# A change to a kernel

A Trainium2 kernel in raw Bass. Each change is traced through the code before it is run; then its result is given, and at the end why.

## The inputs

From the reference program:

~~~python
D_MODEL = 1024
BATCH = 1
SEQ = 512
DEPTH = 1
SB_HEADS = 16
SB_HEAD_DIM = 64
SB_WIDTH = SB_HEADS * SB_HEAD_DIM
RET_HEADS = 4
RET_QK_DIM = 256
RET_V_DIM = 2 * RET_QK_DIM
RET_QK_WIDTH = RET_HEADS * RET_QK_DIM
RET_V_WIDTH = RET_HEADS * RET_V_DIM
N_BRANCH = 2
BLOCK = 128
D_FF = -(-8 * D_MODEL // (3 * 256)) * 256
ROPE_BASE = 10000.0
EPS = 1e-6
N_MOD = 6
IN_SPLITS = (SB_WIDTH, 2 * SB_WIDTH, 3 * SB_WIDTH,
             3 * SB_WIDTH + RET_QK_WIDTH,
             3 * SB_WIDTH + 2 * RET_QK_WIDTH,
             3 * SB_WIDTH + 2 * RET_QK_WIDTH + RET_V_WIDTH,
             3 * SB_WIDTH + 2 * RET_QK_WIDTH + 2 * RET_V_WIDTH)
IN_WIDTH = 3 * SB_WIDTH + 2 * RET_QK_WIDTH + 2 * RET_V_WIDTH + N_BRANCH * D_MODEL
MEM_LEN = 256
MIX_WIDTH = D_MODEL
GDN_HEADS = 4
GDN_HEAD_DIM = 128
GDN_WIDTH = GDN_HEADS * GDN_HEAD_DIM
CFM_WIDTH = MIX_WIDTH - GDN_WIDTH
GDN_SHORT_CONV = 4
CHUNK = 64
CFM_KERNEL = 31
XATTN_HEADS = 4
D_FF_2 = 2816
FFN_CONV = 3
def setup_inputs(seed=0):
    out = dict(first_inputs(seed))
    for name, value in second_inputs(seed + 1).items():
        if name != "x":
            out[name + "_2"] = value
    return out
def setup_inputs(seed=0):
    import zlib
    import numpy as np
    out = dict(_drawn_inputs(seed))
    spreads = {}
    factors = {'g_norm1': 3.233,
     'b_branch': 8.0,
     'g_norm2': 3.221,
     'cfm_ln_b_2': 4.643,
     'ffn_conv_b_2': 3.966,
     'cfm_dw_b_2': 2.728}
    for name, (base, spread) in spreads.items():
        noise = np.random.default_rng([zlib.crc32(name.encode()), seed]).standard_normal(out[name].shape)
        drawn = base * np.exp(spread * noise) if base else spread * noise
        out[name] = jnp.asarray(drawn.astype(out[name].dtype))
    for name, factor in factors.items():
        out[name] = (out[name] * factor).astype(out[name].dtype)
    return out
~~~

## The kernel

This version passes the check below. Parts that the changes do not touch are left out, as marked.

~~~python
from contextlib import ExitStack, contextmanager
import numpy as np
import concourse.bass as bass
from concourse import mybir
F32 = mybir.dt.float32
F32R = mybir.dt.float32r
BF16 = mybir.dt.bfloat16
ALU = mybir.AluOpType
ACT = mybir.ActivationFunctionType
AX = mybir.AxisListType
P = 128
D = 1024
KT = D // P
T = 512
NB = T // P
EPS = 1e-6
UNIT = 1024
RING = 4
AHEAD = RING - 1
# ... lines 20 to 23 left out
RET_VT = 4
D_FF = 2816
FT = D_FF // P
N_MOD = 6
NEG = -1e30
MEM = 256
GDN_H = 4
CONV_G = 4
CONV_C = 31
CONV_F = 3
XH = 4
CFM_T = 4
CFM_SHARED = 9
DVE_TAPS = [(0, j) for j in range(7)] + [(3, j) for j in range(CFM_SHARED)] + [(0, j) for j in range(7, CONV_C)]
POOL_TAPS = [(n, j) for n in (1, 2, 3) for j in range(CFM_SHARED if n == 3 else 0, CONV_C)]
EARLY_POOL = 2
TN_TAPS, LATE_TAPS = 8, 42
X_MIX = 32
TRI_AT = (0, 512, 1024, 896)
TRI_W = tuple(T - P * j for j in range(NB))
TRI = sum(TRI_W)
TRI_ORDER = (0, 1, 3, 2)
class At:
# ... lines 47 to 61 left out
    def own(self, ins):
        ins.then_inc(self.sem, 1)
        self.at = self.at + 1
        self.eng.wait_ge(self.sem, self.at.val())
    def next(self, n=1):
        self.at = self.at + n
        self.eng.wait_ge(self.sem, self.at.val())
# ... lines 69 to 81 left out
PHASES = [
    ("sb_v", 8), ("sb_qk", 16), ("sb_out", 16), ("ret", 64), ("merge", 8), ("out", 8),
    ("ff_in", 44), ("ff_out", 24),
# ... lines 85 to 91 stand in the diff
LEVELS = 7
# ... lines 93 to 104 left out
U0, N_UNITS = starts(PHASES)
T0, _ = starts(TILES)
# ... lines 107 to 119 left out
    small = np.concatenate([
        np.ones((P, P)), s == t,
        -(s >= t).astype(f),
        (s < t).astype(f),
        (s <= t).astype(f),
    ], axis=1).astype(f)
# ... lines 126 to 129 left out
def build_program(nc, dram):
    ctx = ExitStack()
    with ctx:
# ... lines 133 to 147 left out
        x_at = at[0]
        x_hi = fixed("x_hi", (P, KT, T), F32R)
        x_lo = fixed("x_lo", (P, KT, T), F32R)
        cols = fixed("cols", (P, N_COLS))
        small = fixed("small", (P, N_SMALL))
# ... lines 153 to 156 left out
        eps = fixed("eps", (P, 2))
        two_sums = fixed("two_sums", (P, KT + 1))
# ... lines 159 to 165 left out
        rcol = fixed("rcol", (P, 32))
        spare = fixed("spare", (P, T))
        rs_sb = spare[:]
        norm_at = at[0]
        sqacc = fixed("sqacc", (P, T))
        sqt = fixed("sqt", (P, T))
        tn = fixed("tn", (P, 2, T))
        over = at[0]
        def overlay(start, *specs):
            out, o = [], start
            for name, shape, dt in specs:
                t, o = put(name, shape, dt, where=o)
                out.append(t)
            assert o <= nc.sbuf_usable_end, (specs, o - nc.sbuf_usable_end)
            return out, o
        gate_t = tn
        (ada0, adac0), _ = overlay(over, ("ada0", (P, 4, UNIT), F32), ("adac0", (P, 2, UNIT), F32))
# ... lines 183 to 199 left out
        (orh, orl, angles, adac, ada1), _ = overlay(
            o2, ("orh", (P, RET_VT, T), F32R), ("orl", (P, RET_VT, T), F32R),
            ("angles", (P, 2 * T), F32), ("adac", (P, UNIT), F32), ("ada1", (P, UNIT), F32))
        cos, sin = angles[:, 0:T], angles[:, T:2 * T]
        (m_hi,), _ = overlay(over, ("m_hi", (P, KT, T), F32R))
        (m_lo, mt), _ = overlay(o2, ("m_lo", (P, KT, T), F32R), ("mt", (P, 2, T), F32))
        (ht, h_hi, h_lo), _ = overlay(
            over, ("ht", (P, 2, T), F32), ("h_hi", (P, FT, T), F32R), ("h_lo", (P, FT, T), F32R))
        (qkvf, sgate, cfin, cfy, gb, gbt, egr, kb, kdec, bt, dect, xt3, gcols), _ = overlay(
            over, ("qkvf", (P, 12, T), F32), ("sgate", (P, GDN_H, T), F32), ("cfin", (P, CFM_T, T + CONV_C - 1), F32),
            ("cfy", (P, CFM_T, T), F32), ("gb", (P, T), F32), ("gbt", (P, NB, 36), F32), ("egr", (P, GDN_H, T), F32),
            ("kb", (P, GDN_H * T), F32), ("kdec", (P, GDN_H * T), F32), ("bt", (P, NB, T), F32), ("dect", (P, NB, T), F32),
            ("xt3", (P, T), F32), ("gcols", (P, 4, 16), F32))
        kf, vf, qf = qkvf[:, 0:4, :], qkvf[:, 4:8, :], qkvf[:, 8:12, :]
# ... lines 214 to 221 stand in the diff
        def product(m):
            return [sqacc[:], sqt[:], tn[:, 0, :], tn[:, 1, :], late[:, 0, :], late[:, 1, :], late[:, 2, :],
# ... lines 224 to 231 stand in the diff
            ("px", (P, 2, NB, MEM), F32), ("pxt", (P, 2, 2 * T), F32), ("xcols", (P, 2, 3, NB), F32))
        (xo_hi, xo_lo, yv_o), _ = overlay(over, ("xo_hi", (P, KT, T), F32R), ("xo_lo", (P, KT, T), F32R),
                                          ("yv_o", (P, KT, T), F32))
        msq = qx[:, 0:4, :].rearrange("p k n -> p (k n)")
        ht2 = sqt
        (g_hi, g_lo), _ = overlay(over, ("g_hi", (P, FT, T), F32R), ("g_lo", (P, FT, T), F32R))
        (yv2,), _ = overlay(x_at, ("yv2", (P, KT, T), F32))
        acc = ctx.enter_context(nc.psum_tensor("acc", [P, 2 * T], F32))
        aux = ctx.enter_context(nc.psum_tensor("aux", [P, 6 * T], F32))
        rs = aux[:, 5 * T:6 * T]
        def bank(t):
            b = t.slot(2)
            return acc[:, b * T:(b + 1) * T]
# ... lines 245 to 247 left out
        hi_ready, lo_ready, unit_used = sem("hi_ready"), sem("lo_ready"), sem("unit_used")
        acc_free = [sem("acc_free0"), sem("acc_free1")]
        S = {n: sem(n) for n in (
# ... lines 251 to 257 left out
            "log_a_ready", "prob_ready", "qk_hi_ready", "qk_ready", "vp_ready", "tile_done", "osb_hi_ready", "osb_ready",
# ... lines 259 to 265 stand in the diff
            "xz_done", "x_upd", "x_new", "qk_done", "at_ready", "wt_done", "nwt_ready", "vnew_done", "vnew_ready", "o_done",
            "o_ready", "s_done", "s_ready", "qe_ready", "cf_pool", "cf_dve", "cfsum_done", "cfc_ready", "cfsq_ready",
# ... lines 268 to 276 left out
        def _(sp_):
            def load(u):
                s = u.slot(RING)
                if u.i is not None or u.c >= RING:
                    sp_.wait_ge(lo_ready, (u + (1 - RING)).val())
# ... lines 282 to 302 left out
            sp_.wait_ge(S["osb_ready"], PAIRS)
            sp_.dma_start(angles[:], dram["tables"][:, 0:2 * T]).then_inc(S["tables_loaded"], 16)
            load_units(U0["sb_out"] + 4, U0["ret"])
            with sp_.Fori(0, RET_H) as i:
                for j in range(16):
                    if 6 <= j < 14:
                        n = At(2 * KT + j - 6, i, 8)
                        sp_.wait_ge(S["ada_used"], n.val())
# ... lines 311 to 313 left out
                    if j == 3:
                        sp_.wait_ge(S["decay_free"], i + 1)
                        sp_.dma_start(decay[:], dram["tables"][:, bass.ds(i * T + 2 * T, T)]
                                      ).then_inc(S["decay_loaded"], 16)
            rest = U0["ret"] + 64
            load_units(rest, U0["mix_out"] + 4)
            sp_.wait_ge(S["gdn_over"], 1)
            sp_.wait_ge(S["x_ready"], X_MIX)
            sp_.dma_start(memf[:], dram["mem"]).then_inc(S["mem_loaded"], 16)
            load_units(U0["mix_out"] + 4, NU)
            for k in range(KT):
                sp_.wait_ge(S["resid_ready"], k + 1)
                sp_.dma_start(dram["out"][:, k, :], resid[:, k, :]).then_inc(S["stored"], 16)
            sp_.wait_ge(S["stored"], 16 * KT)
        @block.gpsimd
        def _(pool):
# ... lines 330 to 375 left out
            pool.sem_inc(S["cf_pool"], 1)
# ... lines 377 to 390 left out
        def _(act):
            step = Count(act, S["act_step"])
            own = {n: Count(act, S[n]) for n in S}
            def f(out, in_, func=ACT.Copy, **kw):
                return nc.scalar.activation(out, in_, func, **kw)
            def split_hi(u):
                if u.i is None and u.c >= NU:
                    return
                s = u.slot(RING)
                act.wait_ge(raw_loaded[s], (u.div(RING).val() + 1) * 16)
                if u.i is not None or u.c >= RING:
                    act.wait_ge(unit_used, (u + (1 - RING)).val())
                f(w_hi[s][:], raw[s][:]).then_inc(hi_ready, 1)
# ... lines 404 to 409 stand in the diff
                    own["norm_hi"].own(f(x_hi[:, k, :], tn[:, k % 2, :], ACT.Identity,
                                         bias=mod[:, shift * KT + k:shift * KT + k + 1]))
# ... lines 412 to 561 left out
            with loop(act, FT // 2, [(own["gate_ready"], 2), (own["hidden_f"], 2), (own["hidden_hi"], 2)]) as i:
                for n in range(2):
                    u, t = At(U0["ff_in"] + 2 * n, i, 4), At(2 * n)
                    split_hi(u + AHEAD)
                    act.wait_ge(unit_used, (u + 1).val())
# ... lines 567 to 573 left out
            for j in range(24):
# ... lines 575 to 589 stand in the diff
                nc.scalar.sem_inc(acc_free[t.slot(2)], 1)
            def flat(x):
                return x.rearrange("p k n -> p (k n)")
            taps, made = list(POOL_TAPS), [0]
            def cfm_taps(m):
                for _ in range(min(m, len(taps))):
# ... lines 596 to 599 left out
                    if j == 0:
                        own["tap_ready"].own(f(cfy[:, n, :], x, ACT.Identity, scale=w,
                                               bias=cols[:, C0["cfm_b"] + n:C0["cfm_b"] + n + 1]))
# ... lines 603 to 667 left out
            for c in range(NB):
                own["x_turned"].next()
                act.wait_ge(unit_used, U0["gdn_in"] + 28)
                own["x_first"].own(f(xm[:, c, :], aux[:, c * T:(c + 1) * T]))
            assert made[0] <= LATE_TAPS
            for j in range(25, 28):
# ... lines 674 to 719 stand in the diff
            for n in range(6, 8):
                split_hi(At(U0["mix_out"] + n + AHEAD))
            root(1.0 / D)
            for n in range(KT):
                u, t = At(U0["kv"] + n), At(T0["kv"] + n)
                split_hi(u + AHEAD)
                act.wait_ge(unit_used, (u + 1).val())
# ... lines 727 to 743 left out
            XSC = (KT // XH * P) ** -0.5
# ... lines 745 to 788 left out
        def _(dve):
# ... lines 790 to 798 left out
            def take_rs():
                own["rs_ready"].next()
                step.own(V.tensor_copy(rs_sb, rs))
# ... lines 802 to 810 left out
            ready.own(V.tensor_scalar(negone_r[:], sm["ones"], -1.0, None, ALU.mult))
# ... lines 812 to 819 left out
            def invert():
                own["root_ready"].next()
                own["recip_ready"].own(V.reciprocal(rcol[:, 0:NB], rcol[:, 0:NB]))
# ... lines 823 to 837 left out
                def low(k):
                    own["norm_hi"].next()
                    own["x_ready"].own(V.scalar_tensor_tensor(x_lo[:, k, :], tn[:, k % 2, :], shift[:, k:k + 1],
                                                              x_hi[:, k, :].bitcast(F32), ALU.add, ALU.subtract))
# ... lines 842 to 869 left out
                def low(h):
                    own["sp_hi_ready"].next()
                    own["sp_split"].own(V.tensor_tensor(sp_lo[h][:], sp[h][:], sp_hi[h][:].bitcast(F32), ALU.subtract))
# ... lines 873 to 1018 left out
            for n in range(KT):
# ... lines 1020 to 1022 left out
                else:
                    dve.wait_ge(unit_used, U0["ff_out"] + 12 * (n // 4 + 1))
# ... lines 1025 to 1031 left out
                elif not last:
# ... lines 1033 to 1036 left out
                    else:
                        V.tensor_tensor(sqacc[:], sqacc[:], sqt[:], ALU.add).then_inc(S["sq_ready"], 1)
                        own["sq_ready"].skip(2)
# ... lines 1040 to 1047 stand in the diff
                return x.rearrange("p (h n) -> p h n", h=GDN_H)
            def spread(x):
                return x.rearrange("p (h a) -> p h a", a=1).broadcast_to([P, GDN_H, P])
            def repeat(x):
                return x.rearrange("p (a n) -> p a n", a=1).broadcast_to([P, GDN_H, P])
            def flat(x):
                return x.rearrange("p k n -> p (k n)")
            norm_g = [param("norm_g", n * KT, KT) for n in range(6)]
            def next_residual(y, gain, x_gain):
                own["rs_ready"].next()
                def low(k):
                    own["norm_hi"].next()
                    own["x_ready"].own(V.scalar_tensor_tensor(x_lo[:, k, :], resid[:, k, :], x_gain[:, k:k + 1],
                                                              x_hi[:, k, :].bitcast(F32), ALU.mult, ALU.subtract))
# ... lines 1062 to 1074 left out
            def normed_residual(y, gain, x_gain):
# ... lines 1076 to 1082 left out
                def low(k):
                    own["norm_hi"].next()
                    own["x_ready"].own(V.tensor_tensor(x_lo[:, k, :], tn[:, k % 2, :], x_hi[:, k, :].bitcast(F32),
                                                       ALU.subtract))
# ... lines 1087 to 1093 left out
            own["nega_ready"].next()
# ... lines 1095 to 1101 stand in the diff
            def final_norm(k):
                r = resid[:, k, :]
                step.own(V.scalar_tensor_tensor(r, r, param("g_final", k), aux[:, 4 * T:5 * T], ALU.mult, ALU.mult))
            taps = list(DVE_TAPS)
            def cfm_taps(m):
                for _ in range(min(m, len(taps))):
                    n, j = taps.pop(0)
                    x, w, y = cfin[:, n, j:j + T], param("cfm_conv", n * CONV_C + j), cfy[:, n, :]
                    if j == 0:
                        step.own(V.tensor_scalar(y, x, w, param("cfm_b", n), ALU.mult, ALU.add))
                    else:
                        ins = V.scalar_tensor_tensor(y, x, w, y, ALU.mult, ALU.add)
                        (own["cf_dve"] if not taps or (n, j) == (3, CFM_SHARED - 1) else step).own(ins)
            def cfm_tile(n):
                t = t0 + CFM + 2 * n
                dve.wait_ge(unit_used, U0["gdn_in"] + CFM + 2 * n + 1)
# ... lines 1118 to 1122 left out
                    own["gbt_ready"].own(V.tensor_copy(
                        gbt[:], aux[:, 5 * T:6 * T].rearrange("p (c n) -> p c n", c=NB)[:, :, 0:36]))
# ... lines 1125 to 1127 left out
                    own["gb_ready"].own(V.tensor_scalar(gb[0:GDN_H, :], abx[0:GDN_H, :], nega[0:GDN_H, 0:1], None, ALU.mult))
# ... lines 1129 to 1139 left out
            own["gc_seen"].own(V.tensor_scalar(ngc[:], aux[:, 5 * T:5 * T + 16], -1.0, None, ALU.mult))
# ... lines 1141 to 1234 left out
            step.own(V.tensor_copy(egl.rearrange("p (c h) -> p h c", c=NB), egr[:, :, P - 1:T:P]))
# ... lines 1236 to 1242 stand in the diff
            for n in range(n_solve):
                if n + 1 < n_solve:
# ... lines 1245 to 1251 stand in the diff
                if n < n_solve - NB:
                    own["x_upd"].own(V.tensor_tensor(xm[:, c, :], xm[:, c, :], aux[:, (2 + b) * T:(3 + b) * T], ALU.subtract))
                else:
                    own["x_upd"].own(V.tensor_tensor(xt[c], xt[c], aux[:, (4 + b) * T:(5 + b) * T], ALU.subtract))
# ... lines 1256 to 1305 stand in the diff
                free(t)
                step.own(V.tensor_tensor(sqt[:], dst, dst, ALU.mult))
                step.own(V.tensor_tensor(sqacc[:], sqacc[:], sqt[:], ALU.add))
            def end_squares():
# ... lines 1310 to 1328 stand in the diff
            invert()
            next_residual(yv, norm_g[1], norm_g[2])
            for n in range(KT):
                dve.wait_ge(unit_used, U0["xq"] + n + 1)
# ... lines 1333 to 1365 left out
                sublayer_tile(At(T0["xo"] + n), yv_o[:, n, :])
# ... lines 1367 to 1402 left out
        def _(pe):
# ... lines 1404 to 1407 left out
            def wait_bank(t):
                if t.i is not None or t.c >= 2:
                    pe.wait_ge(acc_free[t.slot(2)], t.div(2).val())
            def weights(u):
                pe.wait_ge(lo_ready, (u + 1).val())
                return w_hi[u.slot(RING)], w_lo[u.slot(RING)]
            def three(out, a_hi, a_lo, b_hi, b_lo, first, last):
                M(out, a_hi, b_hi, start=first, stop=False)
                M(out, a_hi, b_lo, start=False, stop=False)
                return M(out, a_lo, b_hi, start=False, stop=last)
            def wt(w, k):
                return w[:, k * P:(k + 1) * P]
            def pair_tiles(u, t, hi, lo, ready):
                wait_bank(t)
                wait_bank(t + 1)
                w = [weights(u), weights(u + 1)]
                for k in range(KT):
                    ready.next()
                    for j, (wh, wl) in enumerate(w):
                        m = three(bank(t + j), wt(wh, k), wt(wl, k), hi[:, k, :], lo[:, k, :], k == 0, k == KT - 1)
                        if k == KT - 1:
                            m.then_inc(unit_used, 1)
# ... lines 1430 to 1436 left out
            def tile(u, t, hi, lo, width=T, extra=0):
                wait_bank(t)
                wh, wl = weights(u)
                for k in range(KT):
                    if extra and k == KT - 1:
                        weights(u + extra)
                    m = three(bank(t)[:, 0:width], wt(wh, k), wt(wl, k), hi[:, k, :], lo[:, k, :], k == 0, k == KT - 1)
                m.then_inc(unit_used, 1 + extra)
# ... lines 1445 to 1456 left out
            def column_sums(at_, sources, blocks=NB):
                for k, src in enumerate(sources):
                    for b in range(blocks):
                        m = M(aux[:, at_ + b:at_ + b + 1], src[:, b * P:(b + 1) * P], ones[:, 0:1],
                              start=k == 0 and b == 0, stop=k == len(sources) - 1, skip_group_check=True)
                return m
            def spread(at_, col, blocks=NB):
                for b in range(blocks):
                    m = M(aux[:, at_ + b * P:at_ + (b + 1) * P], rcol[:, col + b:col + b + 1].broadcast_to([P, P]), ident,
                          start=True, stop=True)
                return m
            def stat(sources=None):
                if sources is None:
                    own["sq_ready"].next()
                column_sums(5 * T, sources or [sqacc]).then_inc(S["stat_ready"], 1)
            def spread_rs():
                own["recip_ready"].next()
                spread(5 * T, 0).then_inc(S["rs_ready"], 1)
# ... lines 1475 to 1489 left out
            token_tiles(At(0), (0, 1, 2, 3), ready=own["x_ready"])
# ... lines 1491 to 1616 left out
            def down(phase, t0, hi, lo):
# ... lines 1618 to 1620 left out
                with pe.Fori(0, 2) as i:
                    for n in range(4):
                        t = At(t0 + n, i, 4)
                        wait_bank(t)
                        for k in range(FT):
# ... lines 1626 to 1629 left out
                            if at_ % KT == 0 or k == 0:
                                wh, wl = weights(u)
                            m = three(bank(t), wt(wh, at_ % KT), wt(wl, at_ % KT), hi[:, k, :], lo[:, k, :],
                                      k == 0, k == FT - 1)
                            if at_ == 4 * FT - 1:
                                weights(u + 1)
                                m.then_inc(unit_used, 2)
                            elif at_ % KT == KT - 1:
                                m.then_inc(unit_used, 1)
# ... lines 1639 to 1641 left out
            g0, t0 = At(U0["gdn_in"]), At(T0["gdn_in"])
# ... lines 1643 to 1655 stand in the diff
            wh, wl = weights(g0)
            for k in range(KT):
                if k == 4:
                    two_stats()
# ... lines 1660 to 1669 stand in the diff
            for c in range(NB):
                m = nc.tensor.transpose(aux[:, 5 * T + c * P:5 * T + (c + 1) * P], gb[:, c * P:(c + 1) * P], ident)
            m.then_inc(S["gb_turned"], 1)
# ... lines 1673 to 1678 left out
            def mask_row(c):
                own["egr_ready"].next()
                for h in range(GDN_H):
                    m = M(aux[:, c * T + h * P:c * T + (h + 1) * P], ident_b[:], causal_b[:], start=False, stop=True,
                          skip_group_check=True)
# ... lines 1684 to 1696 left out
            def head_sums(at_, src):
                for h in range(GDN_H):
                    m = column_sums(at_ + h * NB, [src[:, h * T:(h + 1) * T]])
                return m
            def head_spread(heads, first):
                for n, h in enumerate(heads):
                    m = spread((first + n) * T, h * NB)
                m.then_inc(S["hs_ready"], 1)
# ... lines 1705 to 1774 left out
            def each(bk, lhs, rhs):
                for h in range(GDN_H):
                    hh = slice(h * P, (h + 1) * P)
                    m = M(aux[:, bk * T + h * P:bk * T + (h + 1) * P], lhs[:, hh], rhs[:, hh], start=True, stop=True)
                return m
            n_solve = (LEVELS - 1) * NB
            early = n_solve - NB
            def update(n):
# ... lines 1783 to 1791 stand in the diff
                if n >= 2:
# ... lines 1793 to 1796 left out
            for n in range(n_solve):
# ... lines 1798 to 1803 left out
                each(n % 2, bt[:, n % NB, :], xm[:, n % NB, :]).then_inc(S["zz_done"], 1)
# ... lines 1805 to 1814 left out
            def within(c):
                if c:
                    own["at_ready"].next()
                for h in range(GDN_H):
                    m = M(aux[:, 2 * T + h * P:2 * T + (h + 1) * P], kf[:, h, c * P:(c + 1) * P],
                          qf[:, h, c * P:(c + 1) * P], start=True, stop=True)
# ... lines 1821 to 1829 stand in the diff
                          start=h == 0, stop=c == 0, skip_group_check=True)
                if c:
                    own["nwt_ready"].next()
# ... lines 1833 to 1843 stand in the diff
                pe.wait_ge(S["at_ready"], c + 1)
                if c:
                    pe.wait_ge(S["o_ready"], c)
                for h in range(GDN_H):
                    hh, out = slice(h * P, (h + 1) * P), aux[:, 3 * T + h * P:3 * T + (h + 1) * P]
                    m = M(out, vn[:, hh], att[c % 2][:, hh], start=True, stop=c == 0)
                    if c:
                        m = M(out, before[:, hh], egr[:, h, c * P:(c + 1) * P], start=False, stop=True)
# ... lines 1852 to 1879 stand in the diff
                tile(At(U0["kv"] + n), At(T0["kv"] + n), mem_hi, mem_lo, width=MEM)
                if n == 0:
                    spread_rs()
            token_tiles(At(U0["kv"] + 8), (0, 1), mem_hi, mem_lo)
            stat()
            token_tiles(At(U0["kv"] + 12), (2, 3), mem_hi, mem_lo)
            spread_rs()
            own["x_ready"].next(KT)
            tiles("xq", KT, T0["xq"], x_hi, x_lo)
# ... lines 1889 to 1924 left out
            tiles("xo", KT, T0["xo"], xo_hi, xo_lo, first=4)
# ... lines 1926 to 1970 left out
    heads = []
# ... lines 1972 to 2012 left out
    tables, small, halves = shape_tables()
# ... lines 2014 to 2021 left out
def kernel(**inputs):
# ... lines 2023 to 2026 left out
    dram = {n: nc.dram_tensor(f"in_{n}", a.shape, mybir.dt.from_np(a.dtype), kind="ExternalInput").ap()
            for n, a in arrays.items()}
    dram["out"] = nc.dram_tensor("out", (P, KT, T), F32, kind="ExternalOutput").ap()
# ... lines 2030 to 2033 left out
~~~

## The check

Each version is built for the chip and then run in the instruction-level simulator with its race detector on. The run must end, and the outputs must be finite and agree with the reference within bounds. A version can fail by a data race, a semaphore race, a deadlock, NaN or inf, wrong values, a read of memory that it has not written, or a refusal by the build. The simulator fills memory that was never written with NaN and refuses most reads of bytes that still belong to an earlier tile. The race detector takes semaphore waits and drains, with what follows from them, as order. Queue order serves between TensorE's matmuls and transposes, except in the row-tile case below; on another engine it does not order a compute instruction's write after an earlier compute instruction's read, whatever the distance. It also counts as data races, when nothing orders them, two engines on one PSUM bank and 32-partition quadrant, reads included; two matmuls from different row tiles of one tiling mode into one bank and quadrant; and two Pool instructions in which different Q7 cores both read or both write the same 16 partitions, the cores being counted from each operand's start partition. A wait on an engine's compute instruction covers its earlier compute instructions. Most reads of SBUF or PSUM bytes last written under another tensor's name are refused, padding included.

## Change 1, to the kernel above

~~~diff
--- before.py
+++ after.py
@@ -85,7 +85,7 @@
     ("gdn_in", 28), ("mix_out", 8), ("kv", 16), ("xq", 8), ("xo", 8), ("up", 44), ("down", 24),
 ]
 TILES = [
-    ("first", 188), ("gdn_in", 25), ("mix_out", 8), ("kv", 8), ("xq", 8), ("x_val", 8), ("xo", 8),
+    ("first", 188), ("gdn_in", 25), ("mix_out", 6), ("kv", 8), ("xq", 8), ("x_val", 8), ("xo", 8),
     ("up", 44), ("down", 8),
 ]
 AB, CFM, KVQ, GATE = 0, 1, 9, 21
@@ -214,8 +214,8 @@
         abx, abt = kb[:, 0:T], kb[:, T:2 * T]
         xt = [sqacc[:], sqt[:], gb[:], xt3[:]]
         ngc, egc, bg, egl = [gcols[:, n, :] for n in range(4)]
-        (xm, att2, state2, solve), _ = overlay(x_at, ("xm", (P, NB, T), F32), ("att2", (P, 2, T), F32),
-                                               ("state2", (P, 2, T), F32), ("solve", (P, 4, T), F32))
+        (xm, zs), _ = overlay(x_at, ("xm", (P, NB, T), F32), ("zs", (P, 2, T), F32))
+        nwt, vnew = [bt[:, 0, :], bt[:, 1, :]], [bt[:, 2, :], bt[:, 3, :]]
         late = put("late", (P, 4, T), F32, where=x_at + 24 * 1024)[0]
         def product_at(m):
             return m % 2 if m < TN_TAPS else 2 + m % 2 if m < LATE_TAPS else 2 + (m - LATE_TAPS) % 6
@@ -224,8 +224,8 @@
                     late[:, 3, :]][product_at(m)]
         def product_used(m):
             return max([n + 1 for n in range(m) if product_at(n) == product_at(m)], default=0)
-        att = [att2[:, 0, :], att2[:, 1, :]]
-        state = [state2[:, 0, :], state2[:, 1, :]]
+        att = [kb[:, 0:T], kb[:, T:2 * T]]
+        state = [spare[:], kb[:, 2 * T:3 * T]]
         (memf, mem_hi, mem_lo, yv, kmt, vm, qx, px, pxt, xcols), _ = overlay(
             over, ("memf", (P, KT, MEM), F32), ("mem_hi", (P, KT, MEM), F32R), ("mem_lo", (P, KT, MEM), F32R),
             ("yv", (P, KT, T), F32), ("kmt", (P, KT, MEM), F32), ("vm", (P, 2, D), F32), ("qx", (P, KT, T), F32),
@@ -259,7 +259,7 @@
             "gate_ready", "msb_ready", "qk_rot", "rv_ready", "rsc_done", "rsc_ready", "oraw_ready",
             "oprod_ready", "orh_ready", "or_ready", "merged_f", "merged_hi", "merged",
             "resid_ready", "hidden_f", "hidden_hi", "hidden",
-            "mem_loaded", "nega_ready", "ab_ready", "gb_ready", "gb_turned", "gbt_ready", "gc_done", "egc_ready", "gc_seen",
+            "xg_ready", "xc_ready", "on_hi", "mem_loaded", "nega_ready", "ab_ready", "gb_ready", "gb_turned", "gbt_ready", "gc_done", "egc_ready", "gc_seen",
             "logits_ready", "scaled", "tap_made", "conv_ready", "kvq_ready", "gsq_ready", "gstat_done", "groot_ready", "k_normed", "q_normed",
             "cfin_ready", "gc_row", "egr_ready", "gc_masked", "dec_ready", "beta_row", "kb_ready",
             "kk_done", "xt_ready", "x_turned", "x_first", "kv_turned", "kv_token", "zz_done", "zs_ready",
@@ -404,6 +404,9 @@
             def root(scale):
                 own["stat_ready"].next()
                 own["root_ready"].own(f(rcol[:, 0:NB], rs[:, 0:NB], ACT.Sqrt, scale=scale, bias=eps[:, 0:1]))
+            def roots(sums, scale, dst, done, small=0):
+                step.own(f(sums, sums, ACT.Ln, scale=scale, bias=eps[:, small:small + 1]))
+                done.own(f(dst, sums, ACT.Exp, scale=-0.5))
             def norm_hi(shift):
                 for k in range(KT):
                     own["normed"].next()
@@ -575,15 +578,16 @@
                 split_hi(At(U0["ff_out"] + j + AHEAD))
                 if j == 8:
                     own["nega_ready"].own(f(nega[0:GDN_H, 0:1], cols[0:GDN_H, C0["a_log"]:C0["a_log"] + 1], ACT.Exp))
-                    nc.scalar.preload_act_table_set("sqrt_and_others")
+                    nc.scalar.preload_act_table_set("natural_log_exp_and_others")
                 if j in next_hi:
                     k = next_hi[j]
                     own["res_ready"].next()
                     own["norm_hi"].own(f(x_hi[:, k, :], resid[:, k, :], scale=gain1[:, k:k + 1]))
             f(sqt[:], resid[:, KT - 1, :], ACT.Square).then_inc(S["sq_ready"], 1)
             own["stat_ready"].next()
-            step.own(f(rcol[:, 0:NB], rs[:, 1:2 * NB:2], ACT.Sqrt, scale=1.0 / D, bias=eps[:, 1:2]))
-            own["root_ready"].own(f(rcol[:, NB:2 * NB], rs[:, 0:2 * NB:2], ACT.Sqrt, scale=1.0 / D, bias=eps[:, 0:1]))
+            roots(rs, 1.0 / D, rs_sb, own["rs_ready"], small=1)
+            own["stat_ready"].next()
+            roots(aux[:, 4 * T:5 * T], 1.0 / D, aux[:, 4 * T:5 * T], own["rs_ready"])
             norm_g = [cols[:, C0["norm_g"] + n * KT:C0["norm_g"] + (n + 1) * KT] for n in range(6)]
             g0, t0 = At(U0["gdn_in"]), At(T0["gdn_in"])
             def free(t):
@@ -674,46 +678,69 @@
                 split_hi(g0 + j + AHEAD)
                 cfm_taps(1)
             for n in range((LEVELS - 1) * NB):
-                cfm_taps(1 + n % 2)
+                cfm_taps(2 if n % 4 else 1)
                 if n < (LEVELS - 2) * NB:
                     own["x_turned"].next()
                     own["x_new"].own(f(xt[n % NB], aux[:, (4 + n % 2) * T:(5 + n % 2) * T]))
+            cfm_taps(len(taps))
+            split_hi(At(U0["mix_out"] + AHEAD))
+            def chunk(x, c):
+                return x[:, 0:GDN_H, c * P:(c + 1) * P]
+            def head_rows(b):
+                return aux[:, b * T:(b + 1) * T].rearrange("p (h n) -> p h n", h=GDN_H)
+            def new_values(c):
+                own["vnew_done"].next()
+                own["vnew_ready"].own(f(vnew[c % 2], aux[:, T:2 * T]))
             def w_turned(c):
                 own["wt_done"].next()
-                own["nwt_ready"].own(f(solve[:, c % 2, :], aux[:, 0:T], scale=-1.0))
-            for c in range(NB):
-                own["vnew_done"].next()
-                own["vnew_ready"].own(f(solve[:, 2 + c % 2, :], aux[:, T:2 * T]))
-                if c + 1 < NB:
-                    w_turned(c + 1)
-                cfm_taps(1)
+                own["nwt_ready"].own(f(nwt[c % 2], aux[:, 0:T], scale=-1.0))
+            def take_output(c):
                 own["o_done"].next()
-                own["o_ready"].own(f(vf[:, :, c * P:(c + 1) * P],
-                                     aux[:, 3 * T:4 * T].rearrange("p (h n) -> p h n", h=GDN_H)))
-                cfm_taps(2)
-            own["osq_ready"].own(f(kdec[:], flat(vf), ACT.Square))
-            cfm_taps(len(taps))
-            own["ostat_done"].next()
-            own["groot_ready"].own(f(rcol[:, 0:16], aux[:, 4 * T:4 * T + 16], ACT.Sqrt, bias=eps[:, 0:1], scale=1.0 / P))
-            own["cfc_ready"].next()
-            own["cfsq_ready"].own(f(kb[:], flat(cfy[:, :, :]), ACT.Square))
-            for k in range(GDN_H):
-                if k == 2:
-                    root(1.0 / (CFM_T * P))
+                own["o_ready"].own(f(chunk(vf, c), head_rows(3)))
+                own["osq_ready"].own(f(kdec[:, c * T:(c + 1) * T].rearrange("p (h n) -> p h n", h=GDN_H), chunk(vf, c),
+                                       ACT.Square))
+            def output_root(c):
+                own["ostat_done"].next()
+                roots(rs, 1.0 / P, rs, own["hrecip_ready"])
+            def output_hi(c):
                 own["on_ready"].next()
-                own["norm_hi"].own(f(x_hi[:, k, :], vf[:, k, :]))
+                own["on_hi"].own(f(chunk(x_hi, c), chunk(vf, c)))
+            new_values(0)
+            w_turned(1)
+            take_output(0)
+            new_values(1)
+            w_turned(2)
+            output_root(0)
+            take_output(1)
+            output_hi(0)
+            for k in range(CFM_T):
+                own["cfc_ready"].next()
+                own["cfsq_ready"].own(f(cfin[:, k, 0:T], cfy[:, k, :], ACT.Square))
+            new_values(2)
+            w_turned(3)
+            output_root(1)
+            take_output(2)
+            output_hi(1)
+            own["stat_ready"].next()
+            roots(bank(At(T0["mix_out"] + 1)), 1.0 / (CFM_T * P), bank(At(T0["mix_out"] + 1)), own["rs_ready"])
+            new_values(3)
+            output_root(2)
+            take_output(3)
             for k in range(CFM_T):
                 own["cfn_ready"].next()
                 step.own(f(cfy[:, k, :], cfy[:, k, :], ACT.Silu, bias=cols[:, C0["ln_b"] + k:C0["ln_b"] + k + 1]))
                 own["norm_hi"].own(f(x_hi[:, GDN_H + k, :], cfy[:, k, :]))
-            split_hi(At(U0["mix_out"] + AHEAD))
+                if k == 0:
+                    output_hi(2)
+            output_root(3)
+            output_hi(3)
             act.wait_ge(S["mem_loaded"], 16)
             own["memsq_ready"].own(f(msq, flat(memf[:, :, :]), ACT.Square))
-            for n in range(1, 4):
-                split_hi(At(U0["mix_out"] + n + AHEAD))
+            split_hi(At(U0["mix_out"] + 1 + AHEAD))
+            split_hi(At(U0["mix_out"] + 2 + AHEAD))
             own["memstat_done"].next()
-            own["memroot_ready"].own(f(rcol[:, 0:2], aux[:, 4 * T:4 * T + 2], ACT.Sqrt, scale=1.0 / D, bias=eps[:, 0:1]))
-            for n in range(4, 6):
+            roots(aux[:, 4 * T:4 * T + MEM], 1.0 / D, aux[:, 4 * T:4 * T + MEM], own["memroot_ready"])
+            for n in range(3, 6):
                 split_hi(At(U0["mix_out"] + n + AHEAD))
             own["memn_ready"].next()
             own["mem_hi_ready"].own(f(mem_hi[:], memf[:]))
@@ -1040,8 +1067,6 @@
                 own["norm_hi"].next()
                 own["x_ready"].own(V.scalar_tensor_tensor(x_lo[:, n, :], r, gain1[:, n:n + 1], x_hi[:, n, :].bitcast(F32),
                                                           ALU.mult, ALU.subtract))
-            own["root_ready"].next()
-            own["recip_ready"].own(V.reciprocal(rcol[:, 0:2 * NB], rcol[:, 0:2 * NB]))
             def param(name, k=0, n=1):
                 return cols[:, C0[name] + k:C0[name] + k + n]
             def heads(x):
@@ -1095,7 +1120,7 @@
             step.own(V.tensor_scalar(nega[0:GDN_H, 0:1], nega[0:GDN_H, 0:1], -1.0, None, ALU.mult))
             step.own(V.memset(gb[:], 0.0))
             step.own(V.memset(cfin[:, :, 0:CONV_C - 1], 0.0))
-            take_rs()
+            own["rs_ready"].next()
             dve.wait_ge(unit_used, U0["gdn_in"] + 1)
             evict(tn[:, 1, :], t0, own["logits_ready"])
             own["rs_ready"].next()
@@ -1236,7 +1261,7 @@
             gate_tile(3)
             def keep_halves(n):
                 own["zz_done"].next()
-                own["zs_ready"].own(V.tensor_tensor(heads(solve[:, n % 2, :]), heads(aux[:, (n % 2) * T:(n % 2 + 1) * T]),
+                own["zs_ready"].own(V.tensor_tensor(heads(zs[:, n % 2, :]), heads(aux[:, (n % 2) * T:(n % 2 + 1) * T]),
                                                     repeat(halves[:, 1 + n // NB, :]), ALU.mult))
             n_solve = (LEVELS - 1) * NB
             keep_halves(0)
@@ -1245,7 +1270,7 @@
                     keep_halves(n + 1)
                 if n in (3, 7, 11, 15):
                     query_decay(n // 4)
-                elif n % 2 == 0:
+                elif n % 2 == 0 or n > 16:
                     cfm_taps(1)
                 own["xz_done"].next()
                 c, b = n % NB, n % 2
@@ -1256,50 +1281,57 @@
             def within(c):
                 own["qk_done"].next()
                 own["at_ready"].own(V.tensor_tensor(att[c % 2], aux[:, 2 * T:3 * T], dect[:, c, :], ALU.mult))
+            def chunk(x, c):
+                return x[:, 0:GDN_H, c * P:(c + 1) * P]
+            def next_state(c):
+                after, add = state[c % 2], aux[:, 4 * T:5 * T]
+                if c == 0:
+                    own["s_done"].next()
+                    own["s_ready"].own(V.tensor_copy(after, add))
+                    return
+                if c >= 2:
+                    dve.wait_ge(S["o_done"], c)
+                step.own(V.tensor_tensor(heads(after), heads(state[(c + 1) % 2]), spread(egl[:, c * 4:c * 4 + 4]), ALU.mult))
+                own["s_done"].next()
+                own["s_ready"].own(V.tensor_tensor(after, after, add, ALU.add))
+            def gated_output(c):
+                own["hrecip_ready"].next()
+                o = chunk(vf, c)
+                step.own(V.scalar_tensor_tensor(o, o, param("gdn_g"), heads(rs), ALU.mult, ALU.mult))
+                own["on_ready"].own(V.tensor_tensor(o, o, chunk(sgate, c), ALU.mult))
+            def output_low(c):
+                own["on_hi"].next()
+                own["xg_ready"].own(V.tensor_tensor(chunk(x_lo, c), chunk(vf, c), chunk(x_hi, c).bitcast(F32), ALU.subtract))
             within(0)
-            for c in range(NB):
-                if c + 1 < NB:
-                    after, add = state[c % 2], aux[:, 4 * T:5 * T]
-                    if c == 0:
-                        own["s_done"].next()
-                        own["s_ready"].own(V.tensor_copy(after, add))
-                    else:
-                        if c >= 2:
-                            dve.wait_ge(S["o_done"], c)
-                        step.own(V.tensor_tensor(heads(after), heads(state[(c + 1) % 2]), spread(egl[:, c * 4:c * 4 + 4]),
-                                                 ALU.mult))
-                        own["s_done"].next()
-                        own["s_ready"].own(V.tensor_tensor(after, after, add, ALU.add))
-                    within(c + 1)
-                cfm_taps(5)
             cfm_taps(len(taps))
-            own["groot_ready"].next()
-            own["hrecip_ready"].own(V.reciprocal(rcol[:, 0:16], rcol[:, 0:16]))
+            next_state(0)
+            within(1)
+            next_state(1)
+            within(2)
+            gated_output(0)
             own["cfsum_done"].next()
             for k in range(CFM_T):
-                ins = V.scalar_tensor_tensor(cfy[:, k, :], aux[:, 5 * T:6 * T], -1.0 / (CFM_T * P), cfy[:, k, :],
-                                             ALU.mult, ALU.add)
-                (step if k < CFM_T - 1 else own["cfc_ready"]).own(ins)
-            def low(k, src):
-                own["norm_hi"].next()
-                own["x_ready"].own(V.tensor_tensor(x_lo[:, k, :], src, x_hi[:, k, :].bitcast(F32), ALU.subtract))
-            own["hs_ready"].next()
-            for k in range(GDN_H):
-                if k == 2:
-                    invert()
-                step.own(V.scalar_tensor_tensor(vf[:, k, :], vf[:, k, :], param("gdn_g"), aux[:, k * T:(k + 1) * T],
-                                                ALU.mult, ALU.mult))
-                own["on_ready"].own(V.tensor_tensor(vf[:, k, :], vf[:, k, :], sgate[:, k, :], ALU.mult))
-                if k:
-                    low(k - 1, vf[:, k - 1, :])
-            low(GDN_H - 1, vf[:, GDN_H - 1, :])
+                own["cfc_ready"].own(V.scalar_tensor_tensor(cfy[:, k, :], bank(At(T0["mix_out"])), -1.0 / (CFM_T * P),
+                                                            cfy[:, k, :], ALU.mult, ALU.add))
+            next_state(2)
+            output_low(0)
+            within(3)
+            gated_output(1)
+            output_low(1)
             own["rs_ready"].next()
             for k in range(CFM_T):
-                own["cfn_ready"].own(V.scalar_tensor_tensor(cfy[:, k, :], cfy[:, k, :], param("ln_g", k), rs,
-                                                            ALU.mult, ALU.mult))
-                if k:
-                    low(GDN_H + k - 1, cfy[:, k - 1, :])
-            low(KT - 1, cfy[:, CFM_T - 1, :])
+                own["cfn_ready"].own(V.scalar_tensor_tensor(cfy[:, k, :], cfy[:, k, :], param("ln_g", k),
+                                                            bank(At(T0["mix_out"] + 1)), ALU.mult, ALU.mult))
+                if k == 0:
+                    gated_output(2)
+            for k in range(CFM_T):
+                own["norm_hi"].next()
+                own["xc_ready"].own(V.tensor_tensor(x_lo[:, GDN_H + k, :], cfy[:, k, :], x_hi[:, GDN_H + k, :].bitcast(F32),
+                                                    ALU.subtract))
+                if k == 1:
+                    output_low(2)
+            gated_output(3)
+            output_low(3)
             V.sem_inc(S["gdn_over"], 1)
             def sublayer_tile(t, dst):
                 step.own(V.tensor_copy(dst, bank(t)))
@@ -1310,19 +1342,24 @@
                 V.sem_inc(S["sq_ready"], 1)
                 own["sq_ready"].skip()
             step.own(V.memset(sqacc[:], 0.0))
+            def sublayer_sums(dst):
+                step.own(V.tensor_tensor(sqt[:], dst, dst, ALU.mult))
+                step.own(V.tensor_tensor(sqacc[:], sqacc[:], sqt[:], ALU.add))
             for n in range(KT):
                 dve.wait_ge(unit_used, U0["mix_out"] + n + 1)
-                sublayer_tile(At(T0["mix_out"] + n), yv[:, n, :])
-                if n == 3:
+                if n in (2, 3):
+                    b = (0, 2)[n - 2]
+                    step.own(V.tensor_copy(yv[:, n, :], aux[:, b * T:(b + 1) * T]))
+                    sublayer_sums(yv[:, n, :])
+                else:
+                    sublayer_tile(At(T0["mix_out"] + (n if n < 2 else n - 2)), yv[:, n, :])
+                if n == 4:
                     own["memroot_ready"].next()
-                    own["hrecip_ready"].own(V.reciprocal(rcol[:, 0:2], rcol[:, 0:2]))
-                elif n == 4:
-                    own["hs_ready"].next()
                     for k in range(KT):
                         ins = V.scalar_tensor_tensor(memf[:, k, :], memf[:, k, :], param("mem_g", k),
                                                      aux[:, 4 * T:4 * T + MEM], ALU.mult, ALU.mult)
                         (step if k < KT - 1 else own["memn_ready"]).own(ins)
-                elif n == 6:
+                elif n == 5:
                     own["mem_hi_ready"].next()
                     own["mem_ready"].own(V.tensor_tensor(mem_lo[:], memf[:], mem_hi[:].bitcast(F32), ALU.subtract))
             end_squares()
@@ -1643,13 +1680,11 @@
             tri = small[:, SM0["tri"]:SM0["tri"] + P]
             def two_stats():
                 own["sq_ready"].next(2)
-                for k, (src, w, n) in enumerate(((sqacc, two_sums[:, KT:KT + 1], 0), (spare, two_sums[:, KT:KT + 1], 1),
-                                                 (sqt, two_sums[:, KT:KT + 1], 0), (sqt, two_sums[:, KT - 1:KT], 1))):
-                    for b in range(NB):
-                        at_ = 5 * T + 2 * b + n
-                        m = M(aux[:, at_:at_ + 1], src[:, b * P:(b + 1) * P], w, start=k == 0 and b == 0,
-                              stop=k >= 2, skip_group_check=True)
-                m.then_inc(S["stat_ready"], 1)
+                one, last = two_sums[:, KT:KT + 1].broadcast_to([P, P]), two_sums[:, KT - 1:KT].broadcast_to([P, P])
+                M(rs, one, spare[:], start=True, stop=False)
+                M(rs, last, sqt[:], start=False, stop=True).then_inc(S["stat_ready"], 1)
+                M(aux[:, 4 * T:5 * T], one, sqacc[:], start=True, stop=False)
+                M(aux[:, 4 * T:5 * T], one, sqt[:], start=False, stop=True).then_inc(S["stat_ready"], 1)
             def gdn_tile(n, extra=0):
                 tile(g0 + n, t0 + n, x_hi, x_lo, extra=extra)
             wait_bank(t0)
@@ -1660,10 +1695,7 @@
                 own["x_ready"].next()
                 m = three(bank(t0), wt(wh, k), wt(wl, k), x_hi[:, k, :], x_lo[:, k, :], k == 0, k == KT - 1)
             m.then_inc(unit_used, 1)
-            own["recip_ready"].next()
-            spread(5 * T, 0).then_inc(S["rs_ready"], 1)
             gdn_tile(1)
-            spread(4 * T, NB).then_inc(S["rs_ready"], 1)
             gdn_tile(2)
             gdn_tile(3)
             own["gb_ready"].next()
@@ -1783,9 +1815,9 @@
                 c, b = n % NB, n % 2
                 own["zs_ready"].next()
                 if n < early:
-                    each(2 + b, xt[c], solve[:, b, :]).then_inc(S["xz_done"], 1)
+                    each(2 + b, xt[c], zs[:, b, :]).then_inc(S["xz_done"], 1)
                 else:
-                    each(4 + b, solve[:, b, :], xt[c]).then_inc(S["xz_done"], 1)
+                    each(4 + b, zs[:, b, :], xt[c]).then_inc(S["xz_done"], 1)
             def turn_back(n):
                 c, b = n % NB, 4 + n % 2
                 pe.wait_ge(S["x_upd"], n + 1)
@@ -1821,9 +1853,28 @@
                 m.then_inc(S["qk_done"], 1)
             def w_turned(c):
                 each(0, kb[:, c * T:(c + 1) * T], xt[c]).then_inc(S["wt_done"], 1)
+            def output_sums(c):
+                own["osq_ready"].next()
+                if c:
+                    own["on_ready"].next()
+                M(rs, ones, kdec[:, c * T:(c + 1) * T], start=True, stop=True).then_inc(S["ostat_done"], 1)
+            mix_t = At(T0["mix_out"])
+            def channel_mean():
+                own["cf_dve"].next(2)
+                own["cf_pool"].next()
+                wait_bank(mix_t)
+                for k in range(CFM_T):
+                    m = M(bank(mix_t), ones, cfy[:, k, :], start=k == 0, stop=k == CFM_T - 1)
+                m.then_inc(S["cfsum_done"], 1)
+            def channel_squares():
+                wait_bank(mix_t + 1)
+                for k in range(CFM_T):
+                    own["cfsq_ready"].next()
+                    m = M(bank(mix_t + 1), ones, cfin[:, k, 0:T], start=k == 0, stop=k == CFM_T - 1)
+                m.then_inc(S["stat_ready"], 1)
             within(0)
             for c in range(NB):
-                vn, before = solve[:, 2 + c % 2, :], state[(c + 1) % 2]
+                vn, before = vnew[c % 2], state[(c + 1) % 2]
                 for h in range(GDN_H):
                     hh = slice(h * P, (h + 1) * P)
                     m = M(aux[:, T + h * P:T + (h + 1) * P], xt[c][:, hh], vf[:, h, c * P:(c + 1) * P],
@@ -1833,11 +1884,15 @@
                     own["s_ready"].next()
                     for h in range(GDN_H):
                         hh = slice(h * P, (h + 1) * P)
-                        m = M(aux[:, T + h * P:T + (h + 1) * P], solve[:, c % 2, hh], before[:, hh], start=False, stop=True,
+                        m = M(aux[:, T + h * P:T + (h + 1) * P], nwt[c % 2][:, hh], before[:, hh], start=False, stop=True,
                               skip_group_check=True)
                 m.then_inc(S["vnew_done"], 1)
                 if c + 1 < NB:
                     w_turned(c + 1)
+                if c:
+                    output_sums(c - 1)
+                if c == 1:
+                    channel_mean()
                 own["vnew_ready"].next()
                 if c + 1 < NB:
                     each(4, kdec[:, c * T:(c + 1) * T], vn).then_inc(S["s_done"], 1)
@@ -1852,28 +1907,28 @@
                 m.then_inc(S["o_done"], 1)
                 if c + 1 < NB:
                     within(c + 1)
-            own["osq_ready"].next()
-            head_sums(4 * T, kdec).then_inc(S["ostat_done"], 1)
-            own["cf_dve"].next(2)
-            own["cf_pool"].next()
-            for k in range(CFM_T):
-                m = M(rs, ones, cfy[:, k, :], start=k == 0, stop=k == CFM_T - 1)
-            m.then_inc(S["cfsum_done"], 1)
-            own["hrecip_ready"].next()
-            head_spread(range(GDN_H), 0)
-            own["cfsq_ready"].next()
-            stat([kb[:, k * T:(k + 1) * T] for k in range(CFM_T)])
-            spread_rs()
-            u, t = At(U0["mix_out"]), At(T0["mix_out"])
-            pair_tiles(u, t, x_hi, x_lo, own["x_ready"])
-            tile(u + 2, t + 2, x_hi, x_lo)
+                if c == 2:
+                    channel_squares()
+            mix_u = At(U0["mix_out"])
+            mix_banks = [bank(mix_t), bank(mix_t + 1), aux[:, 0:T], aux[:, 2 * T:3 * T]]
+            mix_w = [weights(mix_u + n) for n in range(4)]
+            own["xc_ready"].next(CFM_T)
+            for k in range(GDN_H, KT):
+                for out, (wh, wl) in zip(mix_banks, mix_w):
+                    three(out, wt(wh, k), wt(wl, k), x_hi[:, k, :], x_lo[:, k, :], k == GDN_H, False)
+                if k == GDN_H:
+                    output_sums(NB - 1)
+            own["xg_ready"].next(NB)
+            for out, (wh, wl) in zip(mix_banks, mix_w):
+                for k in range(GDN_H):
+                    m = three(out, wt(wh, k), wt(wl, k), x_hi[:, k, :], x_lo[:, k, :], False, k == GDN_H - 1)
+                m.then_inc(unit_used, 1)
             own["memsq_ready"].next()
-            column_sums(4 * T, [msq[:, k * MEM:(k + 1) * MEM] for k in range(KT)], 2).then_inc(S["memstat_done"], 1)
-            tile(u + 3, t + 3, x_hi, x_lo)
-            own["hrecip_ready"].next()
-            spread(4 * T, 0, 2).then_inc(S["hs_ready"], 1)
+            for k in range(KT):
+                m = M(aux[:, 4 * T:4 * T + MEM], ones, msq[:, k * MEM:(k + 1) * MEM], start=k == 0, stop=k == KT - 1)
+            m.then_inc(S["memstat_done"], 1)
             for n in range(4, 8):
-                tile(u + n, t + n, x_hi, x_lo)
+                tile(mix_u + n, mix_t + (n - 2), x_hi, x_lo)
             stat()
             own["mem_ready"].next()
             for n in range(KT):
~~~

### Trace

1. Hunks in order.
 - `TILES`: `mix_out` goes from 8 to 6.
 - Overlays: `xm, zs` at `x_at`; `nwt`/`vnew` move into `bt`; `att` into `kb[:, 0:2T]`; `state` into `spare` and `kb[:, 2*T:3*T]`.
 - Semaphores: `xg_ready`, `xc_ready`, `on_hi` are added.
 - ACT: `roots` (Ln, then Exp) replaces the Sqrt with DVE reciprocal; the table preload changes; the tail is rewritten per chunk.
 - DVE: the first reciprocal is removed; `zs` replaces `solve`; more taps run in the solve; `next_state`, `gated_output` and `output_low` appear; the mix loop reads banks 0 and 2 for tiles 2 and 3.
 - PE: `two_stats` becomes full-width sums in banks 4 and 5; spreads are removed; `output_sums`, `channel_mean`, `channel_squares` and a four-bank mix loop are added.

2. Tile counts. `T0["mix_out"]` = 188 + 25 = 213, which is slot 1; 214 is slot 0. `sublayer_tile` runs for n = 0, 1, 4..7 on tiles 213..218, six in all, matching the new entry. The `kv` start moves from 221 to 219 with the same parity. `channel_mean` and `channel_squares` do `wait_bank(mix_t)` and `wait_bank(mix_t + 1)`. The mix matmuls reuse those banks after `own["xc_ready"].next(CFM_T)`, which follows the DVE reads of both. This closes.

3. First statistics. `M(rs, one, spare[:], ...)` and `M(rs, last, sqt[:], ...)` give the old n = 1 sum; bank 4 gets the old n = 0 sum. `stat_ready` rises twice and ACT calls `own["stat_ready"].next()` twice. `rs_ready` was raised twice by PE and is now raised twice by ACT; DVE still waits twice. PE and DVE both lose their `recip_ready` steps and ACT and DVE their `root_ready` steps. Reading and writing fp32 in PSUM from ScalarE is allowed by the Trainium skill's PSUM page. ACT's own `Count` for `rs_ready` may lag PE's earlier increments, so its self-wait can pass early; nothing next on ACT needs that Exp, and DVE waits on the full count. This closes.

4. Other paired counts in the tail.
 - `osq_ready`: ACT 4, PE 4 (`output_sums(0..3)`). `ostat_done`: PE 4, ACT 4.
 - `hrecip_ready`: ACT 4, DVE 4. PE's two waits and DVE's two increments go together. Later uses, if any, are left out.
 - `on_ready`: DVE 4, ACT 4, PE 3. `on_hi`: ACT 4, DVE 4. `norm_hi`: 4 and 4. `hs_ready`: two removed on each side.
 - `cfc_ready` and `cfsq_ready`: 4 each way.
 These agree.

5. `nwt`/`vnew` in `bt`. The solve reads `bt[:, n % NB, :]` up to n = 23. The first new writer is `new_values(0)`, after `vnew_done`, which PE raises after the solve. `nwt[1]` is written after `wt_done`. Rewriting `vnew[0]` for c = 2 follows a `vnew_done` that lies behind PE's reads for c = 0. This closes.

6. `att` in `kb[:, 0:2T]`. Is any `kb` chunk still needed? PE has `each(0, kb[:, c*T:(c+1)*T], xt[c])` in `w_turned(c)`, called for c = 1, 2, 3. Chunk 0 is not read there. Chunk 1 is read by `w_turned(1)` in PE iteration 0, before `within(1)` on the same queue; DVE writes `att[1]` after that `qk_done`. MATMULs complete in program order by the TensorE page of the Trainium skill, so this write is ordered.

7. `state[1] = kb[:, 2*T:3*T]`. Chunk 2 is read by `w_turned(2)`, in PE iteration c = 1, after that iteration's `vnew_done`. Who writes `state[1]`, and after what wait? DVE runs `next_state(0)`, `within(1)`, `next_state(1)`. In `next_state(1)`, `after = state[1]`, the test `if c >= 2` is false, and the first instruction is `step.own(V.tensor_tensor(heads(after), heads(state[(c + 1) % 2]), ...))`. The wait `own["s_done"].next()` comes only after it.
 DVE's latest knowledge of PE is `qk_done` = 2, raised by `within(1)` at the end of PE iteration 0. PE iteration 1 then issues the `xt[1]` products, waits `nwt_ready` and `s_ready`, issues the `nwt` products, raises `vnew_done`, and only then reads `kb[:, 1024:1536]` in `w_turned(2)`.
 Could any other DVE wait cover it? The `s_done` wait in `next_state(0)` is value 1, from iteration 0. The DVE `cfm_taps` waits concern its own taps. `wt_done` is waited on by ACT alone.
 So the DVE write and the PE read of the same SBUF bytes have no order. The write can land first, since DVE needs only `qk_done` 2 while PE still has eight or more fp32 products ahead; then W for chunk 2 is made from state data. In the old code `state2` was separate memory, so this hazard is new.

8. `state[0] = spare` and chunk 3. `next_state(2)` writes `spare` after `o_done` 2, which covers PE's reads of `state[0]` in iteration 1. Chunk 3 of `kb` is not reused. These two close.

9. `x_ready` counts. The old mix phase raised `x_ready` eight times; the new one raises `xc_ready` and `xg_ready` instead. The diff leaves `X_MIX = 32` and SP's `sp_.wait_ge(S["x_ready"], X_MIX)`. Printed fills by then are the first norm, the feed-forward norm and the gdn input, 8 each: 24. The next eight come from `next_residual`, which follows the DVE mix loop. At n = 4 that loop waits `memroot_ready`, ACT needs `mem_loaded` for that, and SP loads `memf` only after the 32. With 24 this is a cycle. The total of 24 rests partly on left-out bodies, but PE's `next` calls of KT per phase agree with it. It would stop the run later than step 7.

10. Mix banks 0 and 2. Bank 0 was last read by ACT's `w_turned(3)`, covered by PE's `nwt_ready` wait in c = 3; bank 2 by DVE's `within(3)`, covered by `S["at_ready"] >= 4`. DVE copies both after `unit_used`. These close.

11. Weighing. Two faults stand: the unordered write of `kb[:, 2*T:3*T]` against `w_turned(2)`, present on every schedule and met in the chunk loop; and the likely SP stall on `x_ready`, met later at the memory load. The earlier one is expected to be reported first, as a data race in SBUF between DVE and PE.

Verdict before the run: it fails with a data race (chance of passing: 3 in 100).

### Result

The version failed with a data race.

~~~text
RaceCondition: Single-core race (core 0)
WRITE(kb_127) without proper synchronization with prior op READ(kb_127) which is PE instruction #6386, but this WRITE is only synchronized with PE instructions through #6377.
Prior Instruction I-9752 :  PE Matmult out=[dt.float32@aux_set:[[3072, 128], [1, 128]]] in=[dt.float32@gb_124_set:[[512, 128], [1, 128]], dt.float32@kb_127_set+1024:[[2048, 128], [1, 128]]] start_tensor_calc=True stop_tensor_calc=True tile_size=(128, 128) tile_position=(0, 0) 
Current Instruction I-5124 : DVE TensorTensor wait:S[at_ready]>=2 out=[dt.float32@kb_127_set+1024:[[2048, 128], [1, 512]]] in=[dt.float32@spare_80_set:[[512, 128], [1, 512]], dt.float32@gcols_132_set+52:[[64, 128], [1, 4], [0, 128]]] op=AluOpType.mult  update:S[dve_step]++1
~~~

## Trying a fix

Step 7 found this: the DVE write to kb+1024 is `next_state(1)` filling `state[1]`; PE #6386 is a `w_turned(2)` read, beyond the covered #6377. A `wt_done` wait at 2 orders it. Step 9's likely `X_MIX` stall is mended through `xg_ready`.

~~~diff
--- before.py
+++ after.py
@@ -319,5 +319,5 @@
             load_units(rest, U0["mix_out"] + 4)
             sp_.wait_ge(S["gdn_over"], 1)
-            sp_.wait_ge(S["x_ready"], X_MIX)
+            sp_.wait_ge(S["xg_ready"], NB)
             sp_.dma_start(memf[:], dram["mem"]).then_inc(S["mem_loaded"], 16)
             load_units(U0["mix_out"] + 4, NU)
@@ -1292,4 +1292,6 @@
                 if c >= 2:
                     dve.wait_ge(S["o_done"], c)
+                else:
+                    dve.wait_ge(S["wt_done"], c + 1)
                 step.own(V.tensor_tensor(heads(after), heads(state[(c + 1) % 2]), spread(egl[:, c * 4:c * 4 + 4]), ALU.mult))
                 own["s_done"].next()
~~~

PE raises `wt_done` once each for chunks 1, 2 and 3, so 2 covers the last read of `kb[:, 2*T:3*T]`. PE reaches it needing only `s_ready` 1 and ACT's `nwt_ready` 1, so no cycle forms. `xg_ready` 4 comes from the last `output_low` and covers earlier DVE work. The remaining risk is a further fault in the rewritten tail or a left-out counter such as PE's `hrecip_ready`; a pass is somewhat more likely than not. Chance of passing: 69 in 100.

The patched version passed the check.

The pass shows that no fault is left which the check meets; the patched version was not run on a chip. The `wt_done` wait cures the race and gives up only the overlap of `next_state(1)`'s first multiply with the PE work up to `w_turned(2)`. The `xg_ready` swap was not tested alone, and its fault rests partly on left-out fills; after `gdn_over` it adds no order.

## Why change 1 failed

The check's rule decides: only semaphore waits and drains, with what follows from them, order two engines. The Trainium skill's architecture page also calls unsynced access a real hazard. Before the change, separate memory, `state2`, protected these lines. A chip could be harmed: nothing holds the DVE write back until PE has run the eight products and `w_turned(2)`.

The trace in hindsight. The forecast was right, and step 7 decided it; its products ahead are the eight between #6377 and #6386: four with `xt[1]` and four with `nwt`.

Step 9 named a second fault, resting partly on left-out bodies: three fills of 8 make 24, and the removed `low` calls gave the other 8 of `X_MIX = 32`. The stall was never run, because the race stopped the failing version first and the patched version no longer waits on `x_ready` there. Its pass fits step 9 without proving it. Step 3 supposed a lagging ACT count for `rs_ready`; the patched version keeps that line and passes.

To carry over. When a buffer is reused for new data, list each read of every chunk under its old name, and check that a wait or an explicit drain at or before the first write, not a later one, orders that write after the read. When increments move to new semaphores, recount the fixed totals others wait for.
